# A change to a kernel

A Trainium2 kernel in Tile for eight cores. Each change is traced through the code before it is run; then its result is given, and at the end why.

## The inputs

From the reference program:

~~~python
D_MODEL = 1024
BATCH = 1
SEQ = 256
DEPTH = 2
GRID_W = 64
CTX_LEN = 256
HEAD_DIM = 64
ROPE_THETA = 10000.0
EPS = 1e-6
NEG_INF = -1e30
Q_BLOCK = 128
POOL_GROUPS = 4
POOL_GROUP_DIM = 64
POOL_DIM = POOL_GROUPS * POOL_GROUP_DIM
POOL_WINDOWS = (2, 4, 8, 16)
B_Q_HEADS = 12
B_KV_HEADS = 4
D_IN_EVEN = POOL_DIM + (B_Q_HEADS + 2 * B_KV_HEADS) * HEAD_DIM
D_MIX_EVEN = POOL_DIM + B_Q_HEADS * HEAD_DIM
C_Q_HEADS = 16
C_KV_HEADS = 4
WINDOW = 128
D_IN_ODD = (C_Q_HEADS + 2 * C_KV_HEADS) * HEAD_DIM
D_MIX_ODD = C_Q_HEADS * HEAD_DIM
PEER_HEADS = 8
PEER_NKEYS = 128
PEER_N_EXPERTS = PEER_NKEYS * PEER_NKEYS
PEER_DKEY = 256
PEER_TOPK = 16
PEER_CHUNK = 128
N_EVEN = (DEPTH + 1) // 2
N_ODD = DEPTH // 2
kernel_name = "hybrid_pool_gqa_swa_peer_dit"
_drawn_inputs = setup_float32
def setup_float32(seed: int = 0) -> dict:
    key = jax.random.key(0)
    ks = jax.random.split(key, 24)
    D = D_MODEL
    nrm = jax.random.normal
    f32 = jnp.float32
    return {
        "x": nrm(ks[0], (BATCH, SEQ, D), f32),
        "c": nrm(ks[1], (BATCH, D), f32),
        "ctx": nrm(ks[2], (BATCH, CTX_LEN, D), f32),
        "c_ctx": nrm(ks[3], (D,), f32),
        "ada_w": nrm(ks[4], (DEPTH, D, 6 * D), f32) * (0.5 * D ** -0.5),
        "ada_b": nrm(ks[5], (DEPTH, 6 * D), f32) * 0.02,
        "norm1_g": 1.0 + 0.05 * nrm(ks[6], (DEPTH, D), f32),
        "norm2_g": 1.0 + 0.05 * nrm(ks[7], (DEPTH, D), f32),
        "final_g": 1.0 + 0.05 * nrm(ks[8], (D,), f32),
        "e_w_in": nrm(ks[9], (N_EVEN, D, D_IN_EVEN), f32) * D ** -0.5,
        "e_q_norm_g": 1.0 + 0.05 * nrm(ks[10], (N_EVEN, HEAD_DIM), f32),
        "e_k_norm_g": 1.0 + 0.05 * nrm(ks[11], (N_EVEN, HEAD_DIM), f32),
        "e_pool_w": nrm(ks[12], (N_EVEN, POOL_GROUPS, POOL_GROUP_DIM, POOL_GROUP_DIM), f32) * POOL_GROUP_DIM ** -0.5,
        "e_pool_scale": 1.0 + 0.1 * nrm(ks[13], (N_EVEN, POOL_DIM), f32),
        "e_w_out": nrm(ks[14], (N_EVEN, D_MIX_EVEN, D), f32) * D_MIX_EVEN ** -0.5,
        "o_w_in": nrm(ks[15], (N_ODD, D, D_IN_ODD), f32) * D ** -0.5,
        "o_sink": nrm(ks[16], (N_ODD, C_Q_HEADS), f32) * 0.5,
        "o_w_out": nrm(ks[17], (N_ODD, D_MIX_ODD, D), f32) * D_MIX_ODD ** -0.5,
        "p_w_q": nrm(ks[18], (DEPTH, D, PEER_HEADS * PEER_DKEY), f32) * D ** -0.5,
        "p_keys1": nrm(ks[19], (DEPTH, PEER_NKEYS, PEER_DKEY // 2), f32) * (PEER_DKEY // 2) ** -0.5,
        "p_keys2": nrm(ks[20], (DEPTH, PEER_NKEYS, PEER_DKEY // 2), f32) * (PEER_DKEY // 2) ** -0.5,
        "p_u": nrm(ks[21], (DEPTH, PEER_N_EXPERTS, D), f32) * D ** -0.5,
        "p_v": nrm(ks[22], (DEPTH, PEER_N_EXPERTS, D), f32),
    }
def setup_float32(seed=0):
    import zlib
    import numpy as np
    out = dict(_drawn_inputs(seed))
    spreads = {}
    factors = {'e_q_norm_g': 3.848, 'e_k_norm_g': 4.708, 'o_sink': 32.169}
    for name, (base, spread) in spreads.items():
        noise = np.random.default_rng([zlib.crc32(name.encode()), seed]).standard_normal(out[name].shape)
        drawn = base * np.exp(spread * noise) if base else spread * noise
        out[name] = jnp.asarray(drawn.astype(out[name].dtype))
    for name, factor in factors.items():
        out[name] = (out[name] * factor).astype(out[name].dtype)
    return out
def setup_inputs():
    return {k: jnp.asarray(v).astype(jnp.bfloat16) for k, v in setup_float32(0).items()}
~~~

## The kernel

This version passes the check below. Parts that the changes do not touch are left out, as marked.

~~~python
import numpy as np
import ml_dtypes
from concourse import bass, mybir
F32 = mybir.dt.float32
F16 = mybir.dt.float16
BF = mybir.dt.bfloat16
U32 = mybir.dt.uint32
ALU = mybir.AluOpType
ACTF = mybir.ActivationFunctionType
AX = mybir.AxisListType
GROUPS = [list(range(8))]
ALL8 = ("core_a", "core_b", "hbm")
# ... lines 13 to 64 left out
    candpos = np.concatenate([
        (np.arange(4)[:, None] * 16 + np.arange(16)[None]).reshape(-1),
        (np.arange(4, 16)[:, None] * 16 + np.arange(4)[None]).reshape(-1),
    ])
    packi = np.concatenate([np.arange(128), candpos]).astype(np.uint32)
    packi = np.tile(packi[None], (128, 1))
    return rope, perm, bones, pool, mask, onehot, sel, packi
def kernel(tc, ins, outs):
    nc = tc.nc
    V, S, T, G, SP = nc.vector, nc.scalar, nc.tensor, nc.gpsimd, nc.sync
# ... lines 75 to 79 left out
    mask_d = nc.inline_tensor(mask_n.reshape(8, 32, 256).astype(bfn), name="mask_c")
    bfc_d = nc.inline_tensor(np.concatenate([np.eye(128), np.ones((128, 128))], 1).astype(bfn), name="bf_c")
    oneh_d = nc.inline_tensor(onehot_n.reshape(32, 128).astype(bfn), name="oneh_c")
    f16c_d = nc.inline_tensor(np.concatenate([np.eye(128), sel_n], 1).astype(np.float16), name="f16_c")
    packi_d = nc.inline_tensor(packi_n, name="packi_c")
    from contextlib import ExitStack
    with ExitStack() as es:
        pool = es.enter_context(tc.tile_pool(name="sb", bufs=1))
        E_ = mybir.EngineType
        es.enter_context(tc.manual_schedule(engines={E_.PE, E_.Activation, E_.DVE, E_.SP}))
        psp = es.enter_context(tc.tile_pool(name="ps", bufs=8, space=bass.MemoryType.PSUM))
        def ps(shape, dt=F32):
            return psp.tile(shape, dt, name="bank", tag="bank")
        def sb(shape, dt, name, bufs=None, tag=None):
            return pool.tile(shape, dt, name=name, tag=tag or name, bufs=bufs or 1)
        def t4(shape, dt, name):
# ... lines 96 to 101 stand in the diff
            shp[axis] = n
            return a.to_broadcast(shp)
        def gate(dma, on):
            tc.add_manual_dep(dma.ins, on.ins.name,
                              mybir.DependencyInfo(mybir.DependencyClass.Sync, mybir.DependencyReason.DATA),
                              reason="pace the prefetch")
        def gather(*sets):
            outs_ = [o for _, os_ in sets for o in os_]
            with tc.collective(replica_groups=GROUPS, shared_outs=[o[:] for o in outs_], sems=len(sets)) as cc:
                tots = []
                for sem, (pairs, _) in zip(cc.sems, sets):
                    tot = 0
                    for kind, o, i, pat in pairs:
                        tot += cc.remote_dma_broadcast_einops(o, i, remote_sem=sem, **{kind: pat})
# ... lines 116 to 122 stand in the diff
        SP.dma_start(out=cvec[:, 1, :], in_=ins["c_ctx"][:].rearrange("(p k) -> p k", k=8))
        def load_ada(l, on=None):
            t = sb([128, 8, 768], BF, f"ada{l}", tag="ab"[l] + "16")
            src = ins["ada_w"][l].rearrange("(p k) n -> p k n", k=8)
# ... lines 127 to 133 left out
        vecsB = sb([12, 128], BF, "vecsB")
        bfc = sb([128, 256], BF, "bfc")
        xin = t2([64, 1024], BF, "xin")
        SP.dma_start(out=vecsA[32:44, :], in_=ins["ada_b"][:, :].rearrange("l (c p) -> (l c) p", p=128))
        SP.dma_start(out=vecsA[0:16, :], in_=ins["norm1_g"][:, :].rearrange("l (c p) -> (l c) p", p=128))
        SP.dma_start(out=vecsA[16:32, :], in_=ins["norm2_g"][:, :].rearrange("l (c p) -> (l c) p", p=128))
        SP.dma_start(out=bfc[:], in_=bfc_d[:, :])
        SP.dma_start(out=xin[0:32, :], in_=ins["x"][0])
        SP.dma_start(out=xin[32:64, :], in_=ins["ctx"][0])
        identb, onesb = bfc[:, 0:128], bfc[:, 128:256]
# ... lines 144 to 163 stand in the diff
        G.iota(iotaA[:], pattern=[[1, 16], [0, 16]], base=0, channel_multiplier=0, allow_small_or_imprecise_dtypes=True)
        eps = sb([128, 1], F32, "eps")
        V.memset(eps[:], EPS)
# ... lines 167 to 188 left out
        def ada_mods(l, al):
            m = al[:].rearrange("p r (j s) -> p (r j) s", s=2).rearrange("p (m c) s -> p m c s", m=6)
            a1 = sb([128, 8, 2], F32, f"a1_{l}")
            a2 = sb([128, 8, 2], F32, f"a2_{l}")
            for a, mi, gi in ((a1, 1, 8 * l), (a2, 4, 16 + 8 * l)):
                V.scalar_tensor_tensor(a[:], m[:, mi], 1.0, bc(vT[:, gi:gi + 8], 2, 2), ALU.add, ALU.mult)
            return dict(sh1=m[:, 0], a1=a1[:], g1=m[:, 2], sh2=m[:, 3], a2=a2[:], g2=m[:, 5])
        vT_ps = ps([128, 44], BF)
        T.transpose(vT_ps[:], vecsA[:], identb[0:44, 0:44])
        vT = sb([128, 56], F32, "vT")
        V.tensor_copy(vT[:, 0:44], vT_ps[:])
        adap = ada_mm(ada_t)
        al0, own0 = ada_send(0, adap)
        xT = sb([128, 8, 64], F32, "xT")
        xps = ps([128, 8, 64], BF)
# ... lines 204 to 212 stand in the diff
            ln = sb([128, 64], F32, "nln")
            S.activation(ln[:, 0:nt], p[:, 0:nt], ACTF.Ln, bias=eps[:], scale=1.0 / 1024)
            rs = sb([128, 64], F32, "nrs")
            S.activation(rs[:, 0:nt], ln[:, 0:nt], ACTF.Exp, scale=-0.5)
            return rs
        def sv_(ap, nt):
            return ap.rearrange("p c (s t) -> p c s t", s=nt // 32)
        def normed(a, b, nt, name):
# ... lines 221 to 227 stand in the diff
                V.tensor_tensor(xa[:, cs, 0:nt], xa[:, cs, 0:nt], bc(rs[:, 0:nt], 1, 4), ALU.mult)
                V.tensor_tensor(sv_(h[:, cs], nt), sv_(xa[:, cs, 0:nt], nt), bc(b[:, cs, 0:ns], 3, 32), ALU.add)
            return h
        def rope_apply(src, nch, dst):
            p = ps([128, nch, 32])
            T.matmul(p[:], permf, src, start=True, stop=True)
            ra = t2([128, 10, 32], F32, "rope1")
            rb = t2([128, 10, 32], F32, "rope2")
            V.tensor_tensor(ra[:, 0:nch], src, bc(ropec[:, 0], 1, nch), ALU.mult)
            V.tensor_tensor(rb[:, 0:nch], p[:], bc(ropec[:, 1], 1, nch), ALU.mult)
            return V.tensor_tensor(dst, ra[:, 0:nch], rb[:, 0:nch], ALU.add)
        def load_u(l):
            raw = sb([128, 16, 1024], BF, f"rawU{l}", tag="big", bufs=2)
# ... lines 241 to 248 stand in the diff
            up = ps([128, 8, 128], BF)
            for c in range(8):
                T.transpose(up[:, c, :], raw[:, e, 128 * c:128 * c + 128], identb)
            if e % 2:
                S.copy(UT[:, e], up[:])
            else:
# ... lines 255 to 263 stand in the diff
            pwq = sb([128, 8, 256], BF, f"pwq{l}", tag="w4", bufs=3)
            kin = sb([128, 2, 128], BF, f"kin{l}", tag="kin")
            for d in (SP.dma_start(out=pwq[:], in_=ins["p_w_q"][l].rearrange("(c p) n -> p c n", p=128)),
                      SP.dma_start(out=kin[:, 0, :], in_=ins["p_keys1"][l]),
                      SP.dma_start(out=kin[:, 1, :], in_=ins["p_keys2"][l])):
                if on is not None:
                    gate(d, on)
            return pwq, kin
        def prep_keys(l, kin):
            kp = ps([128, 2, 128], BF)
            for h in range(2):
                T.transpose(kp[:, h, :], kin[:, h, :], identb)
            kT = sb([128, 2, 128], BF, f"kT{l}")
            V.tensor_copy(kT[:], kp[:])
            return kT
# ... lines 279 to 287 stand in the diff
        def out_proj(w, nt, g1):
            ns = nt // 32
            for c0 in (0, 4):
# ... lines 291 to 294 left out
                cs = slice(c0, c0 + 4)
                ty = t2([128, 4, 64], F32, "ty")
                V.tensor_tensor(sv_(ty[:, :, 0:nt], nt), sv_(yp[:], nt), bc(g1[:, cs, 0:ns], 3, 32), ALU.mult)
                V.tensor_tensor(xT[:, cs, 0:nt], xT[:, cs, 0:nt], ty[:, :, 0:nt], ALU.add)
# ... lines 299 to 304 stand in the diff
            qT = t2([128, 2, C, 8, 16], F16, "qT")
            qps = [ps([128, 8, NT]) for _ in range(2)]
            for i in range(2):
                for h in range(2):
                    for c in range(4):
                        qmm = T.matmul(qps[h][:], pwq[:, 4 * i + c, 128 * h:128 * h + 128], h2[i][:, :, c, :],
# ... lines 311 to 325 left out
            A = sb([128, C, 16, 8, 16], F16, f"A{l}", tag="a16")
            def dense(e):
                ap_ = ps([128, 8, NT])
# ... lines 329 to 336 stand in the diff
            spf = spk[:].bitcast(F32)
            for c in range(C):
                tmps = [sb([128, 128], F32, "mrt", bufs=2) for _ in range(2)]
# ... lines 340 to 359 left out
                for h in range(2):
                    V.max(sv[:, c + h, 8:16], tmps[h][:, 0:112])
            L = sb([128, C, 48], F16, "L")
# ... lines 363 to 368 stand in the diff
            V.tensor_copy(e16[:], eu[:])
            pu = sb([128, 2, C, 16], U32, "pu")
            svu = sv[:].bitcast(U32)
# ... lines 372 to 420 left out
            Vt = hooks["V"]()
            pend = []
            def finish_chunk(c, pr):
                ts = slice(16 * c, 16 * c + 16)
                tp = ps([128, 8, 16])
                for k in range(8):
                    T.matmul(tp[:, k, :], pr[:, 128 * k:128 * k + 128], selh, start=True, stop=True)
# ... lines 428 to 457 stand in the diff
        poolw = sb([128, 2, 64], BF, "poolw")
# ... lines 459 to 648 stand in the diff
        UT1 = sb([128, 16, 8, 128], BF, "UT1", tag="big", bufs=2)
# ... lines 650 to 671 stand in the diff
            for i in range(4):
                for par in range(2):
                    for c in range(8):
                        T.matmul(q1p[64 * par:64 * par + 64, 4 * gp + i, :], wq1v[:, c, gp, par, i, :], hT1[:, c, 0:32], start=c == 0, stop=c == 7)
# ... lines 676 to 744 stand in the diff
~~~

## The check

Each version is built for the chip and then run in the instruction-level simulator with its race detector on. The run must end, and the outputs must be finite and agree with the reference within bounds. A version can fail by a data race, a semaphore race, a deadlock, NaN or inf, wrong values, a read of memory that it has not written, or a refusal by the build. The simulator fills memory that was never written with NaN and refuses most reads of bytes that still belong to an earlier tile. Tile gives a tile its slot at its first write; tiles of one tag take their slots in the order in which the code first writes them, while other ready work may be reordered; a deadlock over slots is found when the kernel is built.

## Change 1, to the kernel above

~~~diff
--- before.py
+++ after.py
@@ -96,6 +96,10 @@
             return sb(shape, dt, name, tag="t4", bufs=8)
         def t2(shape, dt, name):
             return sb(shape, dt, name, tag="t2", bufs=8)
+        def warm(n):
+            j = ps([128, 256])
+            for _ in range(n):
+                T.matmul(j[:], identb, bfc[:], start=True, stop=True)
         def bc(ap, axis, n):
             a = ap.unsqueeze(axis)
             shp = list(a.shape)
@@ -116,7 +120,6 @@
                     tots.append(tot)
                 for sem, tot, (_, os_) in zip(cc.sems, tots, sets):
                     cc.wait_inc(sem, tot, acquire=[o[:] for o in os_])
-        pid = SP.partition_id()
         NATLOG = "natural_log_exp_and_others"
         cvec = sb([128, 2, 8], BF, "cvec")
         SP.dma_start(out=cvec[:, 0, :], in_=ins["c"][0, :].rearrange("(p k) -> p k", k=8))
@@ -144,20 +147,17 @@
         w_in = ins["e_w_in"][0].rearrange("(c p) n -> p c n", p=128)
         wk = sb([128, 8, 256], BF, "wk0", tag="w4", bufs=3)
         SP.dma_start(out=wk[:], in_=w_in[:, :, 1024:1280])
-        f32c = sb([128, 256], F32, "f32c")
-        SP.dma_start(out=f32c[:], in_=f32c_d[:, :])
-        permf, bonesf = f32c[:, 0:128], f32c[:, 128:256]
         for h in range(2):
             SP.dma_start(out=vecsB[h:h + 1, :].rearrange("a (b d) -> a b d", b=2),
                          in_=(ins["e_q_norm_g"], ins["e_k_norm_g"])[h][:, :].unsqueeze(1).to_broadcast([1, 2, 64]))
         SP.dma_start(out=vecsB[2:4, :], in_=ins["e_pool_scale"][:, :].rearrange("l (c p) -> (l c) p", p=128))
         SP.dma_start(out=vecsB[4:12, :], in_=ins["final_g"][:].rearrange("(c p) -> c p", p=128))
+        f32c = sb([128, 256], F32, "f32c")
+        SP.dma_start(out=f32c[:], in_=f32c_d[:, :])
+        permf, bonesf = f32c[:, 0:128], f32c[:, 128:256]
+        pid = SP.partition_id()
         ropec = sb([128, 2, 32], F32, "ropec")
         SP.dma_start(out=ropec[:], in_=rope_d[bass.ds(pid, 1), :, :].rearrange("o p (a t) -> (o p) a t", a=2))
-        wu = sb([128, 8, 256], BF, "wu0", tag="w4", bufs=3)
-        SP.dma_start(out=wu[:], in_=w_in[:, :, 0:256])
-        wv = sb([128, 8, 256], BF, "wv0", tag="w4", bufs=3)
-        SP.dma_start(out=wv[:], in_=w_in[:, :, 1280:1536])
         iota16 = sb([128, 128, 16], F16, "iota16")
         G.iota(iota16[:], pattern=[[1, 128], [0, 16]], base=0, channel_multiplier=0, allow_small_or_imprecise_dtypes=True)
         iotaA = sb([128, 16, 16], F16, "iotaA")
@@ -204,9 +204,10 @@
         for c in range(8):
             T.transpose(xps[:, c, :], xin[:, 128 * c:128 * c + 128], identb[0:64, 0:64])
         V.tensor_copy(xT[:], xps[:])
-        def stats(nt):
+        def stats(t0, t1):
+            nt = t1 - t0
             sq = t2([128, 8, 64], BF, "nsq")
-            S.activation(sq[:, :, 0:nt], xT[:, :, 0:nt], ACTF.Square)
+            S.activation(sq[:, :, 0:nt], xT[:, :, t0:t1], ACTF.Square)
             p = ps([128, 64])
             for c in range(8):
                 T.matmul(p[:, 0:nt], onesb, sq[:, c, 0:nt], start=c == 0, stop=c == 7)
@@ -221,7 +222,7 @@
             ns = nt // 32
             xa = t2([128, 8, 64], F32, "xa")
             V.tensor_tensor(sv_(xa[:, :, 0:nt], nt), sv_(xT[:, :, 0:nt], nt), bc(a[:, :, 0:ns], 3, 32), ALU.mult)
-            rs = stats(nt)
+            rs = stats(0, nt)
             h = sb([128, 8, nt], F16, name, tag="hT")
             for c0 in (0, 4):
                 cs = slice(c0, c0 + 4)
@@ -241,8 +242,8 @@
             UT = sb([128, 16, 8, 128], BF, f"UT{l}", tag="big", bufs=2)
             return raw, UT
         def load_u_piece(l, raw, k, on=None):
-            d = SP.dma_start(out=raw[:, 4 * k:4 * k + 4, :],
-                             in_=ins["p_u"][l, 512 * k:512 * k + 512, :].rearrange("(e p) d -> p e d", p=128))
+            d = SP.dma_start(out=raw[:, 2 * k:2 * k + 2, :],
+                             in_=ins["p_u"][l, 256 * k:256 * k + 256, :].rearrange("(e p) d -> p e d", p=128))
             if on is not None:
                 gate(d, on)
         def transpose_u(raw, UT, e):
@@ -255,9 +256,9 @@
                 V.tensor_copy(UT[:, e], up[:])
         def load_v(l, on):
             Vt = sb([128, 16, 1024], BF, f"Vt{l}", tag="big", bufs=2)
-            for k in range(4):
-                d = SP.dma_start(out=Vt[:, 4 * k:4 * k + 4, :],
-                                 in_=ins["p_v"][l, 512 * k:512 * k + 512, :].rearrange("(e p) d -> p e d", p=128))
+            for k in range(8):
+                d = SP.dma_start(out=Vt[:, 2 * k:2 * k + 2, :],
+                                 in_=ins["p_v"][l, 256 * k:256 * k + 256, :].rearrange("(e p) d -> p e d", p=128))
                 gate(d, on)
             return Vt
         def load_pq(l, on=None):
@@ -279,9 +280,10 @@
         def exchange_kv(kt, nv, cols):
             kv = sb([128, 8, 2, 64], F16, "kall", tag="h2a")
             uvall = sb([128, 4, 512], F16, "uvall", tag="h2b")
-            gather(([("repeat", kv[:].rearrange("p r g t -> p r (g t)"), kt, "R p f -> S p R f")], [kv]),
-                   ([("repeat", uvall[:, q, cols], nv[16 * q:16 * q + 16, :], "R p f -> S (R p) f") for q in range(4)], [uvall]))
-            return kv, uvall
+            gather(([("repeat", kv[:].rearrange("p r g t -> p r (g t)"), kt, "R p f -> S p R f")], [kv]))
+            def send_v():
+                gather(([("repeat", uvall[:, q, cols], nv[16 * q:16 * q + 16, :], "R p f -> S (R p) f") for q in range(4)], [uvall]))
+            return kv, uvall, send_v
         def keyview(kall, par, gp, q0, q1):
             return kall[64 * par:64 * par + 64, :, gp, 16 * q0:16 * q1].rearrange("p r (q t) -> p q r t", t=16)
         mixT = sb([128, 8, 64], F16, "mixT")
@@ -299,6 +301,7 @@
         def peer(l, NT, pwq, kT, UT, h2T, g2, hooks):
             C = NT // 16
             run = lambda k: hooks[k]() if k in hooks else None
+            run2 = lambda k, x: hooks[k](x) if k in hooks else None
             h2 = [sb([128, 8, 4, NT], F16, "h2" + x, tag="h2" + x) for x in "ab"]
             gather(*[([("repeat", h2[i][:].rearrange("p r c t -> p r (c t)"), h2T[:, 4 * i:4 * i + 4, :].rearrange("p c t -> p (c t)"),
                         "R p f -> S p R f")], [h2[i]]) for i in range(2)])
@@ -329,8 +332,8 @@
                 for c in range(8):
                     T.matmul(ap_[:], UT[:, e, c, :], h2[c // 4][:, :, c % 4, :], start=c == 0, stop=c == 7)
                 S.activation(A[:, :, e], ap_[:].rearrange("p r (c t) -> p c r t", t=16), ACTF.Gelu)
-            n1 = 8 if C == 4 else 10
-            for e in range(n1):
+            n0, n1 = (7, 10) if C == 4 else (6, 10)
+            for e in range(n0):
                 dense(e)
                 run(("dense", e))
             v = sb([128, C, 2, 16], F32, "v16")
@@ -363,6 +366,9 @@
             gx = sb([128, C, 16], F32, "gx")
             V.tensor_tensor(gx[:], sv[:], sv[:, :, 0:1].to_broadcast([128, C, 16]), ALU.subtract)
             S.activation(gx[:], gx[:], ACTF.Exp)
+            for e in range(n0, n1):
+                dense(e)
+                run(("dense", e))
             eu = sb([128, C, 2, 16], U32, "eu")
             V.tensor_scalar(eu[:], v[:].bitcast(U32), 0x7F, None, ALU.bitwise_and)
             e16 = sb([128, C, 2, 16], F16, "e16")
@@ -428,30 +434,99 @@
                 ty = t2([128, 8, 16], F32, "pty")
                 V.tensor_tensor(ty[:], tp[:], bc(g2[:, :, c // 2], 2, 16), ALU.mult)
                 V.tensor_tensor(xT[:, :, ts], xT[:, :, ts], ty[:], ALU.add)
+                run(("done", c))
             for c in range(C):
                 V.tensor_tensor(A[:, c], A[:, c], Grs[c][:].rearrange("p r e t -> p e r t"), ALU.mult)
                 vp = [ps([128, 512]) for _ in range(2)]
+                po = t2([128, 1024], F16, "pout")
                 for j in range(2):
                     for e in range(16):
                         mm = T.matmul(vp[j][:], A[:, c, e].rearrange("p r t -> p (r t)"), Vt[:, e, 512 * j:512 * j + 512],
                                       start=e == 0, stop=e == 15)
-                if ("v", c) in hooks:
-                    hooks[("v", c)](mm)
-                po = t2([128, 1024], F16, "pout")
-                S.copy(po[:, 0:512], vp[0][:])
-                S.copy(po[:, 512:1024], vp[1][:])
+                    if j == 0:
+                        run2(("v", c), mm)
+                    S.copy(po[:, 512 * j:512 * j + 512], vp[j][:])
                 pr = t2([128, 1024], F16, "prec")
                 gather(([("rearrange", pr[:], po[:], "R (S t) d -> S (R t) d")], [pr]))
                 pend.append((c, pr))
-                if len(pend) > 1:
+                if len(pend) > 2:
                     finish_chunk(*pend.pop(0))
             for p_ in pend:
                 finish_chunk(*p_)
         wq = sb([128, 8, 768], BF, "wq0", tag="b16")
-        for h in range(2):
-            gate(SP.dma_start(out=wq[:, 4 * h:4 * h + 4, :], in_=w_in[:, 4 * h:4 * h + 4, 256:1024]), own0)
+        for h in range(4):
+            d = SP.dma_start(out=wq[:, 2 * h:2 * h + 2, :], in_=w_in[:, 2 * h:2 * h + 2, 256:1024])
+            if h:
+                gate(d, own0)
+        wu = sb([128, 8, 256], BF, "wu0", tag="w4", bufs=3)
+        SP.dma_start(out=wu[:], in_=w_in[:, :, 0:256])
+        wv = sb([128, 8, 256], BF, "wv0", tag="w4", bufs=3)
+        SP.dma_start(out=wv[:], in_=w_in[:, :, 1280:1536])
+        rs = stats(0, 64)
+        xn = t2([128, 8, 64], F32, "xn")
+        V.tensor_tensor(xn[:], xT[:], bc(rs[:], 1, 8), ALU.mult)
+        warm(24)
+        m0 = ada_mods(0, al0)
+        hT = sb([128, 8, 64], F16, "hT0", tag="hT")
+        for c0 in (0, 4):
+            cs = slice(c0, c0 + 4)
+            V.tensor_tensor(sv_(xn[:, cs], 64), sv_(xn[:, cs], 64), bc(m0["a1"][:, cs], 3, 32), ALU.mult)
+            V.tensor_tensor(sv_(hT[:, cs], 64), sv_(xn[:, cs], 64), bc(m0["sh1"][:, cs], 3, 32), ALU.add)
+        vB_ps = ps([128, 12], BF)
+        T.transpose(vB_ps[:], vecsB[:], identb[0:12, 0:12])
+        V.tensor_copy(vT[:, 44:56], vB_ps[:])
+        kp_ = ps([128, 2, 64])
+        for gp in range(2):
+            for c in range(8):
+                T.matmul(kp_[:, gp, :], wk[:, c, 128 * gp:128 * gp + 128], hT[:, c, :], start=c == 0, stop=c == 7)
+        wqv = wq[:].rearrange("p c (gp par i d) -> p c gp par i d", gp=2, par=2, i=3)
+        def q_proj(gp):
+            p = ps([128, 3, 64])
+            for i in range(3):
+                for par in range(2):
+                    for c in range(8):
+                        T.matmul(p[64 * par:64 * par + 64, i, :], wqv[:, c, gp, par, i, :], hT[:, c, :], start=c == 0, stop=c == 7)
+            return p
+        qkrs = t2([128, 8, 64], F32, "qrs")
+        qsq = t2([128, 8, 64], F32, "qsq")
+        qn = t2([128, 8, 64], F32, "qn")
+        fl = lambda t, i0, i1: t[:, i0:i1].rearrange("p a t -> p (a t)")
+        def norm_ss(p, i0, i1):
+            S.activation(qsq[:, i0:i1], p[:], ACTF.Square)
+            ss = ps([128, (i1 - i0) * 64])
+            T.matmul(ss[:], bonesf, fl(qsq, i0, i1), start=True, stop=True)
+            return ss
+        def norm_fin(p, ss, i0, i1, gcol):
+            S.activation(fl(qkrs, i0, i1), ss[:], ACTF.Ln, bias=eps[:], scale=1.0 / 64)
+            S.activation(fl(qkrs, i0, i1), fl(qkrs, i0, i1), ACTF.Exp, scale=-0.5)
+            V.scalar_tensor_tensor(qn[:, i0:i1], p[:], vT[:, gcol:gcol + 1], qkrs[:, i0:i1], ALU.mult, ALU.mult)
+        kss = norm_ss(kp_, 6, 8)
+        norm_fin(kp_, kss, 6, 8, 45)
+        qp0 = q_proj(0)
+        k0 = sb([128, 2, 2, 32], F16, "k0")
+        k0i = rope_apply(qn[:, 6:8, 0:32], 2, k0[:, :, 0])
+        V.tensor_copy(k0[:, :, 1], qn[:, 6:8, 32:64])
+        uv = sb([64, 512], F16, "uv")
+        kall, uvall, send_v = exchange_kv(k0[:].rearrange("p g s t -> p (g s t)"), uv, slice(0, 512))
+        qp1 = q_proj(1)
+        qss0 = norm_ss(qp0, 0, 3)
+        qss1 = norm_ss(qp1, 3, 6)
+        uvp = ps([64, 512])
+        for j, w in enumerate((wu, wv)):
+            for c in range(8):
+                T.matmul(uvp[:, 256 * j:256 * j + 256], hT[:, c, :], w[:, c, :], start=c == 0, stop=c == 7)
+        norm_fin(qp0, qss0, 0, 3, 44)
+        norm_fin(qp1, qss1, 3, 6, 44)
+        uvi = S.copy(uv[:], uvp[:])
+        send_v()
+        qk = sb([128, 2, 6, 32], F16, "qk")
+        rope_apply(qn[:, 0:6, 0:32], 6, qk[:, 0])
+        V.tensor_copy(qk[:, 1], qn[:, 0:6, 32:64])
+        rawU, UT = load_u(0)
+        load_u_piece(0, rawU, 0, k0i)
+        load_u_piece(0, rawU, 1, k0i)
         f16c = sb([128, 144], F16, "f16c")
-        SP.dma_start(out=f16c[:], in_=f16c_d[:, :])
+        gate(SP.dma_start(out=f16c[:], in_=f16c_d[:, :]), k0i)
         identh, selh = f16c[:, 0:128], f16c[:, 128:144]
         poolc = sb([128, 2, 4, 32], F16, "poolc")
         SP.dma_start(out=poolc[:], in_=pool_d[bass.ds(pid, 1), :, :].rearrange("o p (q g t) -> (o p) q g t", q=2, g=4))
@@ -459,190 +534,149 @@
         for par in range(2):
             SP.dma_start(out=poolw[64 * par:64 * par + 64, :, :],
                          in_=ins["e_pool_w"][0].rearrange("(gp par) c d -> par c gp d", par=2)[par])
-        packi = sb([128, 240], U32, "packi")
-        SP.dma_start(out=packi[:], in_=packi_d[:, :])
-        iota1, candpos = packi[:, 0:128], packi[:, 128:240]
-        rawU, UT = load_u(0)
-        load_u_piece(0, rawU, 0)
-        rs = stats(64)
-        xn = t2([128, 8, 64], F32, "xn")
-        V.tensor_tensor(xn[:], xT[:], bc(rs[:], 1, 8), ALU.mult)
-        vB_ps = ps([128, 12], BF)
-        T.transpose(vB_ps[:], vecsB[:], identb[0:12, 0:12])
-        V.tensor_copy(vT[:, 44:56], vB_ps[:])
-        m0 = ada_mods(0, al0)
-        hT = sb([128, 8, 64], F16, "hT0", tag="hT")
-        for c0 in (0, 4):
-            cs = slice(c0, c0 + 4)
-            V.tensor_tensor(sv_(xn[:, cs], 64), sv_(xn[:, cs], 64), bc(m0["a1"][:, cs], 3, 32), ALU.mult)
-            V.tensor_tensor(sv_(hT[:, cs], 64), sv_(xn[:, cs], 64), bc(m0["sh1"][:, cs], 3, 32), ALU.add)
-        kp_ = ps([128, 2, 64])
-        for gp in range(2):
-            for c in range(8):
-                T.matmul(kp_[:, gp, :], wk[:, c, 128 * gp:128 * gp + 128], hT[:, c, :], start=c == 0, stop=c == 7)
-        uvp = ps([64, 512])
-        for j, w in enumerate((wu, wv)):
-            for c in range(8):
-                T.matmul(uvp[:, 256 * j:256 * j + 256], hT[:, c, :], w[:, c, :], start=c == 0, stop=c == 7)
-        qkrs = t2([128, 8, 64], F32, "qrs")
-        qsq = t2([128, 8, 64], F32, "qsq")
-        qn = t2([128, 8, 64], F32, "qn")
-        def head_norm(p, i0, i1, gcol):
-            f = lambda t: t[:, i0:i1].rearrange("p a t -> p (a t)")
-            S.activation(qsq[:, i0:i1], p[:], ACTF.Square)
-            ss = ps([128, (i1 - i0) * 64])
-            T.matmul(ss[:], bonesf, f(qsq), start=True, stop=True)
-            S.activation(f(qkrs), ss[:], ACTF.Ln, bias=eps[:], scale=1.0 / 64)
-            S.activation(f(qkrs), f(qkrs), ACTF.Exp, scale=-0.5)
-            V.scalar_tensor_tensor(qn[:, i0:i1], p[:], vT[:, gcol:gcol + 1], qkrs[:, i0:i1], ALU.mult, ALU.mult)
-        head_norm(kp_, 6, 8, 45)
-        uv = sb([64, 512], F16, "uv")
-        S.copy(uv[:], uvp[:])
-        k0 = sb([128, 2, 2, 32], F16, "k0")
-        V.tensor_copy(k0[:, :, 1], qn[:, 6:8, 32:64])
-        k0i = rope_apply(qn[:, 6:8, 0:32], 2, k0[:, :, 0])
-        kall, uvall = exchange_kv(k0[:].rearrange("p g s t -> p (g s t)"), uv, slice(0, 512))
-        wqv = wq[:].rearrange("p c (gp par i d) -> p c gp par i d", gp=2, par=2, i=3)
-        qp_ = ps([128, 6, 64])
-        for gp in range(2):
-            for i in range(3):
-                for par in range(2):
-                    for c in range(8):
-                        T.matmul(qp_[64 * par:64 * par + 64, 3 * gp + i, :], wqv[:, c, gp, par, i, :], hT[:, c, :], start=c == 0, stop=c == 7)
-        head_norm(qp_, 0, 6, 44)
-        qk = sb([128, 2, 6, 32], F16, "qk")
-        V.tensor_copy(qk[:, 1], qn[:, 0:6, 32:64])
-        rope_apply(qn[:, 0:6, 0:32], 6, qk[:, 0])
-        for e in range(4):
-            transpose_u(rawU, UT, e)
-        pos_ = [ps([128, 192]) for _ in range(2)]
-        def attn_scores(g):
-            gp, par = g // 2, g % 2
-            rows = slice(64 * par, 64 * par + 64)
-            Pm = t2([96, 768], F16, "Pm")
-            sm = sb([96, 8], F32, "sm", bufs=2)
-            sps = [ps([96, 512]), ps([96, 256])]
-            for s in range(2):
-                mm = T.matmul(sps[s][:], qk[rows, s, 3 * gp:3 * gp + 3, :], keyview(kall, par, gp, 2 * s, 4), start=True, stop=True)
-            for s in range(2):
-                nk = 512 - 256 * s
-                off = 512 * s
-                V.reduce_max(sm[:, 4 * s:4 * s + 1], sps[s][:], axis=AX.X)
-                V.tensor_scalar(sm[:, 4 * s + 1:4 * s + 2], sm[:, 4 * s:4 * s + 1], -0.125, None, ALU.mult)
-                S.activation(Pm[:, off:off + nk], sps[s][:], ACTF.Exp, bias=sm[:, 4 * s + 1:4 * s + 2], scale=0.125,
-                             accum_out=sm[:, 4 * s + 2:4 * s + 3])
-            for s in range(2):
-                nk = 512 - 256 * s
-                off = 512 * s
-                V.reciprocal(sm[:, 4 * s + 3:4 * s + 4], sm[:, 4 * s + 2:4 * s + 3])
-                V.tensor_scalar(Pm[:, off:off + nk], Pm[:, off:off + nk], sm[:, 4 * s + 3:4 * s + 4], None, ALU.mult)
-            return Pm, mm
-        def attn_out(g, Pm):
-            gp, par = g // 2, g % 2
-            rows = slice(64 * par, 64 * par + 64)
-            tp = ps([128, 6, 96], F16)
-            for k in range(6):
-                T.transpose(tp[:, k, :], Pm[:, 128 * k:128 * k + 128], identh[0:96, 0:96])
-            PT = t2([128, 6, 128], F16, "PT")
-            S.copy(PT[:, :, 0:96], tp[:])
-            po = pos_[gp]
-            vc = slice(256 + 64 * g, 320 + 64 * g)
-            for k in range(4):
-                T.matmul(po[rows, 0:96], uvall[:, k, vc], PT[:, k, 0:96], start=k == 0, stop=k == 3)
-            for k in range(2):
-                T.matmul(po[rows, 96:192], uvall[:, 2 + k, vc], PT[:, 4 + k, 0:96], start=k == 0, stop=k == 1)
-        def pool_branch():
-            pp = ps([128, 2, 64])
-            for g in range(4):
-                gp, par = g // 2, g % 2
-                for s in range(2):
-                    for q in range(2):
-                        T.matmul(pp[64 * par:64 * par + 64, gp, 32 * s:32 * s + 32], uvall[:, 2 * s + q, 64 * g:64 * g + 64],
-                                 poolc[:, q, g, :], start=q == 0, stop=q == 1)
-            pT = sb([128, 2, 64], F16, "pT")
-            S.copy(pT[:], pp[:])
-            for par in range(2):
-                sl = slice(64 * par, 64 * par + 64)
-                pm = ps([128, 2, 64])
-                for gp in range(2):
-                    T.matmul(pm[sl, gp, :], poolw[sl, gp, :], pT[sl, gp, :], start=True, stop=True)
-                for gp in range(2):
-                    V.tensor_scalar(mixT[sl, gp, :], pm[sl, gp, :], vT[sl, 46 + gp:47 + gp], None, ALU.mult)
-        def mix_evac(gp):
-            src = pos_[gp][:].rearrange("p (s i t) -> p s i t", s=2, i=3)
-            for s in range(2):
-                V.tensor_copy(mixT[:, 2 + 3 * gp:5 + 3 * gp, 32 * s:32 * s + 32], src[:, s])
-        P0, smm = attn_scores(0)
-        load_u_piece(0, rawU, 1, smm)
         wout = sb([128, 8, 1024], BF, "wout0", tag="c16")
         w = ins["e_w_out"][0]
-        SP.dma_start(out=wout[:, 0:2, :], in_=w[0:256, :].rearrange("(c p) n -> p c n", p=128))
+        gate(SP.dma_start(out=wout[:, 0:2, :], in_=w[0:256, :].rearrange("(c p) n -> p c n", p=128)), uvi)
         for gp in range(2):
             for par in range(2):
                 g = 2 * gp + par
                 SP.dma_start(out=wout[64 * par:64 * par + 64, 2 + 3 * gp:5 + 3 * gp, :],
                              in_=w[256 + 192 * g:448 + 192 * g, :].rearrange("(i d) n -> d i n", d=64))
+        for k in range(2, 8):
+            load_u_piece(0, rawU, k)
         pwq0, kin0 = load_pq(0)
-        load_u_piece(0, rawU, 2)
-        load_u_piece(0, rawU, 3)
-        P1, _ = attn_scores(1)
-        attn_out(0, P0)
-        P2, _ = attn_scores(2)
-        attn_out(1, P1)
-        mix_evac(0)
-        P3, _ = attn_scores(3)
-        attn_out(2, P2)
-        pool_branch()
-        attn_out(3, P3)
-        mix_evac(1)
-        for e in range(4, 8):
+        packi = sb([128, 240], U32, "packi")
+        SP.dma_start(out=packi[:], in_=packi_d[:, :])
+        iota1, candpos = packi[:, 0:128], packi[:, 128:240]
+        po0 = ps([128, 2, 192])
+        Pms, sps = [], []
+        for g in range(4):
+            gp, par = g // 2, g % 2
+            rows = slice(64 * par, 64 * par + 64)
+            if par == 0:
+                sc = ps([96, 2, 256])
+            sl_ = ps([96, 512])
+            T.matmul(sl_[:], qk[rows, 0, 3 * gp:3 * gp + 3, :], keyview(kall, par, gp, 0, 4), start=True, stop=True)
+            T.matmul(sc[:, par, :], qk[rows, 1, 3 * gp:3 * gp + 3, :], keyview(kall, par, gp, 2, 4), start=True, stop=True)
+            sps.append((sl_[:], sc[:, par, :]))
+            Pms.append(t2([96, 768], F16, "Pm"))
+        for gp in range(2):
+            sm = sb([96, 4, 4], F32, "sm", bufs=2)
+            for par in range(2):
+                for s in range(2):
+                    V.reduce_max(sm[:, 0, 2 * par + s:2 * par + s + 1], sps[2 * gp + par][s], axis=AX.X)
+            V.tensor_scalar(sm[:, 1], sm[:, 0], -0.125, None, ALU.mult)
+            for par in range(2):
+                for s in range(2):
+                    i = 2 * par + s
+                    S.activation(Pms[2 * gp + par][:, 512 * s:768 if s else 512], sps[2 * gp + par][s], ACTF.Exp,
+                                 bias=sm[:, 1, i:i + 1], scale=0.125, accum_out=sm[:, 2, i:i + 1])
+            V.reciprocal(sm[:, 3], sm[:, 2])
+            for par in range(2):
+                for s in range(2):
+                    i = 2 * par + s
+                    pm = Pms[2 * gp + par][:, 512 * s:768 if s else 512]
+                    V.tensor_scalar(pm, pm, sm[:, 3, i:i + 1], None, ALU.mult)
+        def attn_T(g):
+            tp = ps([128, 6, 96], F16)
+            for k in range(6):
+                T.transpose(tp[:, k, :], Pms[g][:, 128 * k:128 * k + 128], identh[0:96, 0:96])
+            PT = t2([128, 6, 128], F16, "PT")
+            if g % 2:
+                V.tensor_copy(PT[:, :, 0:96], tp[:])
+            else:
+                S.copy(PT[:, :, 0:96], tp[:])
+            return PT
+        def attn_PV(g, PT):
+            gp, par = g // 2, g % 2
+            rows = slice(64 * par, 64 * par + 64)
+            vc = slice(256 + 64 * g, 320 + 64 * g)
+            for k in range(4):
+                T.matmul(po0[rows, gp, 0:96], uvall[:, k, vc], PT[:, k, 0:96], start=k == 0, stop=k == 3)
+            for k in range(2):
+                T.matmul(po0[rows, gp, 96:192], uvall[:, 2 + k, vc], PT[:, 4 + k, 0:96], start=k == 0, stop=k == 1)
+        pp = ps([128, 2, 64])
+        for g in range(4):
+            gp, par = g // 2, g % 2
+            for s in range(2):
+                for q in range(2):
+                    T.matmul(pp[64 * par:64 * par + 64, gp, 32 * s:32 * s + 32], uvall[:, 2 * s + q, 64 * g:64 * g + 64],
+                             poolc[:, q, g, :], start=q == 0, stop=q == 1)
+        pT = sb([128, 2, 64], F16, "pT")
+        S.copy(pT[:], pp[:])
+        PT0 = attn_T(0)
+        for par in range(2):
+            sl = slice(64 * par, 64 * par + 64)
+            pm = ps([128, 2, 64])
+            for gp in range(2):
+                T.matmul(pm[sl, gp, :], poolw[sl, gp, :], pT[sl, gp, :], start=True, stop=True)
+            for gp in range(2):
+                V.tensor_scalar(mixT[sl, gp, :], pm[sl, gp, :], vT[sl, 46 + gp:47 + gp], None, ALU.mult)
+        PT1 = attn_T(1)
+        attn_PV(0, PT0)
+        PT2 = attn_T(2)
+        attn_PV(1, PT1)
+        PT3 = attn_T(3)
+        attn_PV(2, PT2)
+        for e in range(3):
             transpose_u(rawU, UT, e)
+        attn_PV(3, PT3)
+        for gp in range(2):
+            src = po0[:, gp, :].rearrange("p (s i t) -> p s i t", s=2, i=3)
+            for s in range(2):
+                (V.tensor_copy if s else S.copy)(mixT[:, 2 + 3 * gp:5 + 3 * gp, 32 * s:32 * s + 32], src[:, s])
         out_proj(wout, 64, m0["g1"])
+        for e in range(3, 5):
+            transpose_u(rawU, UT, e)
         h2T = normed(m0["a2"], m0["sh2"], 64, "h2T")
         kT0 = prep_keys(0, kin0)
-        for e in range(8, 16):
+        for e in range(5, 16):
             transpose_u(rawU, UT, e)
         st = {}
         def after_q0(qmm):
             st["ada"] = load_ada(1, qmm)
             st["V0"] = load_v(0, qmm)
-            w_in1 = ins["o_w_in"][0].rearrange("(c p) n -> p c n", p=128)
-            wq1 = sb([128, 8, 1024], BF, "wq1", tag="c16")
-            for h in range(2):
-                gate(SP.dma_start(out=wq1[:, 4 * h:4 * h + 4, :], in_=w_in1[:, 4 * h:4 * h + 4, 0:1024]), qmm)
-            wk1 = sb([128, 8, 256], BF, "wk1", tag="w4", bufs=3)
-            gate(SP.dma_start(out=wk1[:], in_=w_in1[:, :, 1024:1280]), qmm)
-            wv1 = sb([128, 8, 256], BF, "wv1", tag="w4", bufs=3)
-            gate(SP.dma_start(out=wv1[:], in_=w_in1[:, :, 1280:1536]), qmm)
-            st["w1"] = wq1, wk1, wv1
             maskc = sb([32, 256], BF, "maskc")
-            gate(SP.dma_start(out=maskc[:], in_=mask_d[bass.ds(pid, 1), :, :].rearrange("o p k -> (o p) k")), qmm)
+            SP.dma_start(out=maskc[:], in_=mask_d[bass.ds(pid, 1), :, :].rearrange("o p k -> (o p) k"))
             onehc = sb([32, 128], BF, "onehc")
-            gate(SP.dma_start(out=onehc[:], in_=oneh_d[:, :]), qmm)
+            SP.dma_start(out=onehc[:], in_=oneh_d[:, :])
             sinkb = sb([128, 4], BF, "sinkb")
             for i in range(4):
-                gate(SP.dma_start(out=sinkb[32 * i:32 * i + 32, :],
-                                  in_=ins["o_sink"][:, :].rearrange("o (g i) -> o i g", i=4)[:, i, :].to_broadcast([32, 4])), qmm)
+                SP.dma_start(out=sinkb[32 * i:32 * i + 32, :],
+                             in_=ins["o_sink"][:, :].rearrange("o (g i) -> o i g", i=4)[:, i, :].to_broadcast([32, 4]))
             st["attn1"] = maskc, onehc, sinkb
         def ada1_pe():
             st["adap"] = ada_mm(st["ada"])
         def ada1():
             st["al1"], mm = ada_send(1, st["adap"])
-            wout1 = sb([128, 8, 1024], BF, "wout1", tag="b16")
-            for gp in range(2):
-                for par in range(2):
-                    g = 2 * gp + par
-                    gate(SP.dma_start(out=wout1[64 * par:64 * par + 64, 4 * gp:4 * gp + 4, :],
-                                      in_=ins["o_w_out"][0, 256 * g:256 * g + 256, :].rearrange("(i d) n -> d i n", d=64)), mm)
-            st["wout1"] = wout1
-        def load_l1(mm=None):
-            raw = sb([128, 16, 1024], BF, "rawU1", tag="big", bufs=2)
-            for k in range(4):
-                load_u_piece(1, raw, k)
-            st["raw1"] = raw
-            st["pq1"] = load_pq(1)
+        def load_w1(mm):
+            w_in1 = ins["o_w_in"][0].rearrange("(c p) n -> p c n", p=128)
+            wk1 = sb([128, 8, 256], BF, "wk1", tag="w4", bufs=3)
+            gate(SP.dma_start(out=wk1[:], in_=w_in1[:, :, 1024:1280]), mm)
+            wq1 = sb([128, 8, 1024], BF, "wq1", tag="c16")
+            for h in range(4):
+                gate(SP.dma_start(out=wq1[:, 2 * h:2 * h + 2, :], in_=w_in1[:, 2 * h:2 * h + 2, 0:1024]), mm)
+            wv1 = sb([128, 8, 256], BF, "wv1", tag="w4", bufs=3)
+            gate(SP.dma_start(out=wv1[:], in_=w_in1[:, :, 1280:1536]), mm)
+            st["w1"] = wq1, wk1, wv1
+            st["raw1"] = sb([128, 16, 1024], BF, "rawU1", tag="big", bufs=2)
+        def load_u1(k0_, k1_):
+            def go(mm):
+                for k in range(k0_, k1_):
+                    load_u_piece(1, st["raw1"], k, mm)
+                if k1_ == 8:
+                    wout1 = sb([128, 8, 1024], BF, "wout1", tag="b16")
+                    for gp in range(2):
+                        for par in range(2):
+                            g = 2 * gp + par
+                            SP.dma_start(out=wout1[64 * par:64 * par + 64, 4 * gp:4 * gp + 4, :],
+                                         in_=ins["o_w_out"][0, 256 * g:256 * g + 256, :].rearrange("(i d) n -> d i n", d=64))
+                    st["wout1"] = wout1
+                    st["pq1"] = load_pq(1)
+            return go
         peer(0, 64, pwq0, kT0, UT, h2T, m0["g2"],
-             {"qmm": after_q0, "mid_pe": ada1_pe, "mid": ada1, "V": lambda: (load_l1(), st["V0"])[1]})
+             {"qmm": after_q0, "mid_pe": ada1_pe, "mid": ada1, "V": lambda: st["V0"],
+              ("v", 0): load_w1, ("v", 1): load_u1(0, 4), ("v", 2): load_u1(4, 8)})
         wq1, wk1, wv1 = st["w1"]
         maskc, onehc, sinkb = st["attn1"]
         rawU1 = st["raw1"]
@@ -650,22 +684,24 @@
         m1 = ada_mods(1, st["al1"])
         sinkf = sb([128, 4], F32, "sinkf")
         V.tensor_copy(sinkf[:], sinkb[:])
+        warm(16)
         hT1 = normed(m1["a1"], m1["sh1"], 64, "hT1")
         k1p = ps([128, 2, 64])
         for gp in range(2):
             for c in range(8):
                 T.matmul(k1p[:, gp, :], wk1[:, c, 128 * gp:128 * gp + 128], hT1[:, c, :], start=c == 0, stop=c == 7)
-        v1p = ps([64, 256])
-        for c in range(8):
-            T.matmul(v1p[:], hT1[:, c, :], wv1[:, c, :], start=c == 0, stop=c == 7)
         qk1f = t2([128, 10, 32], F32, "qk1f")
         V.tensor_copy(qk1f[:, 8:10], k1p[:, :, 0:32])
         k1 = sb([128, 2, 2, 32], F16, "k1", tag="k0")
         S.copy(k1[:, :, 1], k1p[:, :, 32:64])
         v1 = sb([64, 256], F16, "v1", tag="uv")
+        v1p = ps([64, 256])
+        for c in range(8):
+            T.matmul(v1p[:], hT1[:, c, :], wv1[:, c, :], start=c == 0, stop=c == 7)
+        rope_apply(qk1f[:, 8:10], 2, k1[:, :, 0])
         S.copy(v1[:], v1p[:])
-        rope_apply(qk1f[:, 8:10], 2, k1[:, :, 0])
-        kall, uvall = exchange_kv(k1[:].rearrange("p g s t -> p (g s t)"), v1, slice(256, 512))
+        kall, uvall, send_v = exchange_kv(k1[:].rearrange("p g s t -> p (g s t)"), v1, slice(256, 512))
+        send_v()
         q1p = ps([128, 8, 32])
         wq1v = wq1[:].rearrange("p c (gp par i d) -> p c gp par i d", gp=2, par=2, i=4)
         for gp in range(2):
@@ -676,69 +712,86 @@
         S.copy(qk1f[:, 0:8], q1p[:])
         qk1 = sb([128, 8, 32], F16, "qk1", tag="qk")
         rope_apply(qk1f[:, 0:8], 8, qk1[:])
-        pos1 = ps([128, 2, 128])
-        def attn1_scores(g):
+        po1 = ps([128, 2, 128])
+        sps, Pms = [], []
+        for g in range(4):
             gp, par = g // 2, g % 2
             rows = slice(64 * par, 64 * par + 64)
             sp = ps([128, 512])
             T.matmul(sp[:, 0:256], onehc[:], maskc[:], start=True, stop=False)
             T.matmul(sp[:, 0:256], qk1[rows, 4 * gp:4 * gp + 4, :], keyview(kall, par, gp, 0, 2), start=False, stop=True)
             T.matmul(sp[:, 256:512], qk1[rows, 4 * gp:4 * gp + 4, :], keyview(kall, par, gp, 2, 4), start=True, stop=True)
-            sm = sb([128, 8], F32, "sm1", bufs=2)
-            V.reduce_max(sm[:, 0:1], sp[:], axis=AX.X)
-            V.scalar_tensor_tensor(sm[:, 1:2], sm[:, 0:1], 0.125, sinkf[:, g:g + 1], ALU.mult, ALU.max)
-            V.tensor_scalar(sm[:, 2:3], sm[:, 1:2], -1.0, None, ALU.mult)
-            Pm = t2([128, 512], F16, "Pm1")
-            S.activation(Pm[:], sp[:], ACTF.Exp, bias=sm[:, 2:3], scale=0.125, accum_out=sm[:, 3:4])
-            S.activation(sm[:, 4:5], sinkf[:, g:g + 1], ACTF.Exp, bias=sm[:, 2:3], scale=1.0)
-            V.tensor_tensor(sm[:, 5:6], sm[:, 3:4], sm[:, 4:5], ALU.add)
-            V.reciprocal(sm[:, 6:7], sm[:, 5:6])
-            V.tensor_scalar(Pm[:], Pm[:], sm[:, 6:7], None, ALU.mult)
-            return Pm
-        def attn1_out(g, Pm):
+            sps.append(sp)
+            Pms.append(t2([128, 512], F16, "Pm1"))
+        for gp in range(2):
+            sm = sb([128, 7, 2], F32, "sm1", bufs=2)
+            sk = sinkf[:, 2 * gp:2 * gp + 2]
+            for par in range(2):
+                V.reduce_max(sm[:, 0, par:par + 1], sps[2 * gp + par][:], axis=AX.X)
+            V.scalar_tensor_tensor(sm[:, 1], sm[:, 0], 0.125, sk, ALU.mult, ALU.max)
+            V.tensor_scalar(sm[:, 2], sm[:, 1], -1.0, None, ALU.mult)
+            V.tensor_tensor(sm[:, 3], sk, sm[:, 1], ALU.subtract)
+            for par in range(2):
+                S.activation(Pms[2 * gp + par][:], sps[2 * gp + par][:], ACTF.Exp, bias=sm[:, 2, par:par + 1], scale=0.125,
+                             accum_out=sm[:, 4, par:par + 1])
+            S.activation(sm[:, 5], sm[:, 3], ACTF.Exp)
+            V.tensor_tensor(sm[:, 6], sm[:, 4], sm[:, 5], ALU.add)
+            V.reciprocal(sm[:, 6], sm[:, 6])
+            for par in range(2):
+                pm = Pms[2 * gp + par]
+                V.tensor_scalar(pm[:], pm[:], sm[:, 6, par:par + 1], None, ALU.mult)
+        def attn1_T(g):
+            tp = ps([128, 4, 128], F16)
+            for k in range(4):
+                T.transpose(tp[:, k, :], Pms[g][:, 128 * k:128 * k + 128], identh)
+            PT = t2([128, 6, 128], F16, "PT")
+            if g % 2:
+                V.tensor_copy(PT[:, 0:4, :], tp[:])
+            else:
+                S.copy(PT[:, 0:4, :], tp[:])
+            return PT
+        def attn1_PV(g, PT):
             gp, par = g // 2, g % 2
             rows = slice(64 * par, 64 * par + 64)
-            tp = ps([128, 4, 128], F16)
-            for k in range(4):
-                T.transpose(tp[:, k, :], Pm[:, 128 * k:128 * k + 128], identh)
-            PT = t2([128, 6, 128], F16, "PT")
-            S.copy(PT[:, 0:4, :], tp[:])
             vc = slice(256 + 64 * g, 320 + 64 * g)
             for k in range(4):
-                T.matmul(pos1[rows, gp, :], uvall[:, k, vc], PT[:, k, :], start=k == 0, stop=k == 3)
-        for e in range(4):
+                T.matmul(po1[rows, gp, :], uvall[:, k, vc], PT[:, k, :], start=k == 0, stop=k == 3)
+        PT0 = attn1_T(0)
+        PT1 = attn1_T(1)
+        attn1_PV(0, PT0)
+        PT2 = attn1_T(2)
+        attn1_PV(1, PT1)
+        PT3 = attn1_T(3)
+        attn1_PV(2, PT2)
+        for e in range(3):
             transpose_u(rawU1, UT1, e)
-        P0 = attn1_scores(0)
-        P1 = attn1_scores(1)
-        attn1_out(0, P0)
-        P2 = attn1_scores(2)
-        attn1_out(1, P1)
-        P3 = attn1_scores(3)
-        attn1_out(2, P2)
-        attn1_out(3, P3)
-        V.tensor_copy(mixT[:, :, 0:32], pos1[:].rearrange("p g (i t) -> p (g i) t", t=32))
-        for e in range(4, 6):
+        attn1_PV(3, PT3)
+        for gp in range(2):
+            (V.tensor_copy if gp else S.copy)(mixT[:, 4 * gp:4 * gp + 4, 0:32], po1[:, gp, :].rearrange("p (i t) -> p i t", t=32))
+        out_proj(st["wout1"], 32, m1["g1"])
+        for e in range(3, 5):
             transpose_u(rawU1, UT1, e)
-        out_proj(st["wout1"], 32, m1["g1"])
         h2T1 = normed(m1["a2"], m1["sh2"], 32, "h2T1")
         pwq1, kin1 = st["pq1"]
         kT1 = prep_keys(1, kin1)
-        for e in range(6, 16):
+        for e in range(5, 16):
             transpose_u(rawU1, UT1, e)
         def after_q1(qmm):
             st["V1"] = load_v(1, qmm)
-        peer(1, 32, pwq1, kT1, UT1, h2T1, m1["g2"], {"qmm": after_q1, "V": lambda: st["V1"]})
-        rs = stats(32)
-        xn = t2([128, 8, 64], F32, "xn")
-        V.tensor_tensor(xn[:, :, 0:32], xT[:, :, 0:32], bc(rs[:, 0:32], 1, 8), ALU.mult)
-        ob = sb([128, 8, 32], BF, "ob")
-        V.tensor_tensor(ob[:], xn[:, :, 0:32], bc(vT[:, 48:56], 2, 32), ALU.mult)
-        op = ps([32, 8, 128], BF)
-        for c in range(8):
-            T.transpose(op[:, c, :], ob[:, c, :], identb)
-        orow = t2([32, 1024], BF, "orow")
-        V.tensor_copy(orow[:], op[:].rearrange("t c p -> t (c p)"))
         oall = t4([128, 2, 1024], BF, "oall")
-        gather(([("repeat", oall[:, q, :], orow[16 * q:16 * q + 16, :], "R p f -> S (R p) f") for q in range(2)], [oall]))
-        for q in range(2):
+        def emit(q):
+            t0 = 16 * q
+            rs = stats(t0, t0 + 16)
+            xn = t2([128, 8, 16], F32, "xn")
+            V.tensor_tensor(xn[:], xT[:, :, t0:t0 + 16], bc(vT[:, 48:56], 2, 16), ALU.mult)
+            ob = sb([128, 8, 16], BF, "ob")
+            V.tensor_tensor(ob[:], xn[:], bc(rs[:, 0:16], 1, 8), ALU.mult)
+            op = ps([16, 8, 128], BF)
+            for c in range(8):
+                T.transpose(op[:, c, :], ob[:, c, :], identb)
+            orow = t2([16, 1024], BF, "orow")
+            V.tensor_copy(orow[:], op[:].rearrange("t c p -> t (c p)"))
+            gather(([("repeat", oall[:, q, :], orow[:], "R p f -> S (R p) f")], [oall[:, q, :]]))
             SP.dma_start(out=outs[0][0].rearrange("(r q t) d -> q r t d", q=2, t=16)[q], in_=oall[:, q, :])
+        peer(1, 32, pwq1, kT1, UT1, h2T1, m1["g2"],
+             {"qmm": after_q1, "V": lambda: st["V1"], ("done", 0): lambda: emit(0), ("done", 1): lambda: emit(1)})
~~~

### Trace

**Step 1. The hunks in order.**
- `warm(n)`: one `bank` tile, n matmuls, no reader.
- `pid` moves below the `f32c` load. The `f32c`, `wu`, `wv` DMAs move.
- `stats(t0, t1)`: column slice of `xT`.
- U and V loads: 8 pieces of 2 rows instead of 4 of 4 (tag `big`).
- `exchange_kv`: two collectives; the second is deferred into `send_v` (tags `h2a`, `h2b`).
- `peer`: dense split n0/n1, `run2`, `("done", c)`, per-half `S.copy` into `po`, `pend` depth 2.
- Layer 0: reordered projections, K first; Q in two banks; batched scores in `sl_` and shared `sc`; one output bank `po0`.
- Hooks: `load_w1`, `load_u1` (tags `w4`, `c16`, `b16`, `big`).
- Layer 1: `warm(16)`, batched softmax `sm1`, `po1`.
- `emit(q)`: per-half final norm, gather and store.

**Step 2. `warm`.** `T.matmul(j[:], identb, bfc[:], start=True, stop=True)` has K=128, M=128, N=256, giving 1024 B of fp32 per partition in one bank. `bfc` is loaded much earlier. `j` has only PE writers, in order, and nothing reads it. It frees after the last matmul.

**Step 3. `pid`.** The printed uses are `rope_d[bass.ds(pid, 1)...]`, `pool_d` and `mask_d`, all after the new assignment. The body of `load_ada` past its `src` line is left out. Whether it names `pid` cannot be read, and the verdict does not rest on it.

**Step 4. U and V pieces.** k=0 covers rows 0:2 and experts 0:256; k=3 covers 6:8 and 768:1024; k=7 covers 14:16 and 1792:2048. Layer 0 issues 0, 1, then `range(2, 8)`. Layer 1 issues 0..3 and 4..7. All 16 rows are written before the transposes, in code order.

**Step 5. SP order: can a gate deadlock?** `wq` pieces 1..3 wait on `own0`, which comes from `ada_send(0, adap)`, coded earlier. `wu` and `wv` follow them. `k0i` needs `wk`, `f32c`, `ropec`, all ahead of it on SP. `wout0` waits on `uvi`, which needs `wu` and `wv`, also ahead. `pwq0` takes the slot of `wk0`, last read by `kp_`. No gate waits on a load queued behind it.

**Step 6. Split exchange.** `gather(([...], [kv]))` passes one set, so one semaphore. `uv` is captured by the closure; `uvi = S.copy(uv[:], uvp[:])` precedes `send_v()`. `k0[:, :, 0]` and `k0[:, :, 1]` are both written before the K gather. Layer 1 sends columns 256:512 only, and attention there reads `256 + 64 * g` upward, so unwritten columns are not read.

**Step 7. Layer 0 norms and banks.** First writes run `kp_`, `kss`, `qp0`, rope `p`, `qp1`, `qss0`, `qss1`, `uvp`: eight banks. The second rope bank can reuse `kp_`, whose last reader is `norm_fin(kp_, ...)`. ACT order is Square K, Ln, Exp, Square `qp0`, Square `qp1`, Ln and Exp twice, `uv` copy; every input comes from PE work not waiting on a later ACT instruction. `qsq[:, 0:3]`, `[3:6]`, `[6:8]` are each written before their read. `qn` takes one PSUM input per instruction.

**Step 8. The shared `sc` bank.** `sc[:, par, :]` holds 2 × 256 fp32, exactly 2048 B. The par 0 operands start at partition 0 and the par 1 operands at 64, so two row tiles write the same bank and quadrants. The Trainium skill's PSUM page says different row tiles may not access one bank at once and that software must keep them apart. Could they overlap? PE order is `sl_`(0) N=512, `sc[:,0]` N=256, `sl_`(1) N=512, `sc[:,1]` N=256. The skill's TensorE page says MATMULs start and complete in program order. `sl_`(1) therefore starts no earlier than `sc[:,0]`, and streams 512 columns through rows 64:128. `sc[:,1]` uses those same rows and must follow them, by which time the 256-column `sc[:,0]` has streamed out. The separation comes from an intervening instruction, not a semaphore; a detector that treats row tiles as unordered could still object. For values: each write is a complete start/stop group on disjoint columns, and `start` clears bits, not data.

**Step 9. Attention slots.** Banks: four `sl_` and two `sc`, then `pp` and `tp` make eight. `pm` takes a score bank freed by the exps. Those come earlier on ACT than `S.copy(pT...)` and need only scores and DVE maxima. `po0` is first written in `attn_PV(0)`. `po0` is 1536 B, with groups opened and closed one after another. In `t2`, `Pms` follow `xin`, `nsq`, `xn`, `qsq`, `qrs`, `qn` and four rope tiles; even rotating, `Pms[3]` replaces `qn`, last read by the `qk` copy. PT tiles replace rope tiles. All are free.

**Step 10. Softmax.** `sm[:, 0]`, `[:, 2]` get all four columns before `sm[:, 1]` and the reciprocal. In layer 1, `sm[:, 3]` is sink minus max, the same quantity as the old bias form. `sm[:, 6]` is a sum, then an in-place reciprocal. Shapes are [128, 2] throughout.

**Step 11. `peer` and hooks.** C=4: dense 0..6, then 7..9 after `gx`; C=2: 0..5, then 6..9. The code for the remaining experts is left out. `load_w1` fires at chunk 0: `wk1` replaces `wu0`, `wv1` replaces `wv0`, `wq1` replaces `wout0`, all read long before. `rawU1` is first written at chunk 1, into the slot of `UT`, whose dense readers precede. `wout1` replaces `ada1`, read by `ada_mm`. `pwq1` replaces `pwq0`. In `t2` for C=4: `po0, pr0, po1, pr1, po2, pr2, pty0, po3`, then `pr3` replaces `po0`, already sent.

**Step 12. `emit`.** For C=2, `finish_chunk(0)`, `emit(0)`, `finish_chunk(1)`, `emit(1)` run after both chunk gathers. `emit(0)` reads `xT[:, :, 0:16]`, already updated; chunk 1 writes 16:32. Scaling by `final_g` then `rs` commutes up to rounding. `op` is [16, 8, 128] bf16, 2048 B. Gather q fills its own half of `oall`, whose partition 16r+t matches the store's `(r q t)` layout. The halves are disjoint.

**Step 13. Weighing.** Slots, gates and arithmetic close. The riskiest new access is `sc[:, par, :]` from two row tiles into one bank, kept apart by the 512-column `sl_` matmul between them on the second row tile. The forecast is a pass, with a reported PSUM bank conflict as the likeliest alternative.

Verdict before the run: it passes the check (chance of passing: 64 in 100).

### Result

The version failed with a data race.

~~~text
concourse.bass_interp.WorkerRaceCondition: Worker process crashed during simulation: 1 (exit code 1), 2 (exit code 1), 3 (exit code 1), 4 (exit code 1), 5 (exit code 1), 6 (exit code 1), 7 (exit code 1), 8 (exit code 1)
Worker 1 raised bass_rust.PsumBankConflict: PSUM bank conflict (core 0): PE WRITE(bank_498) and the earlier PE WRITE(bank_498) both use PSUM bank 7, partitions 0-31, and nothing orders them: the earlier instruction is PE instruction #445 and engine PE is only synchronized with PE instructions through #441. PSUM collision: two Tensor Engine matmuls from different row tiles (stationary operands at SBUF partitions 0 and 64, tiling mode 64x128) write the same PSUM bank quadrant (partitions 0-95 and 0-95) without ordering. The PE array runs different row tiles of one tiling mode concurrently; on tr [cut]
Prior Instruction I-501 :  PE Matmult out=[dt.float32@bank_498_set:[[512, 96], [1, 256]]] in=[dt.float16@kall_366_set+32:[[1024, 64], [16, 2], [128, 8], [1, 16]], dt.float16@qk_458_set+192:[[384, 64], [1, 96]]] start_tensor_calc=True stop_tensor_calc=True tile_size=(64, 128) tile_position=(0, 0) ldweights=False  layer=timed_kernel
Current Instruction I-505 :  PE Matmult out=[dt.float32@bank_498_set+256:[[512, 96], [1, 256]]] in=[dt.float16@kall_366_set+65568:[[1024, 64], [16, 2], [128, 8], [1, 16]], dt.float16@qk_458_set+24768:[[384, 64], [1, 96]]] start_tensor_calc=True stop_tensor_calc=True tile_size=(64, 128) tile_position=(64, 0) ldweights=False  update:S[PE_88]+=3 layer=timed_kernel
Prior Instruction Traceback:
File "kernel.py", line 560, in kernel
T.matmul(sc[:, par, :], qk[rows, 1, 3 * gp:3 * gp + 3, :], keyview(kall, par, gp, 2, 4), start=True, stop=True)
~~~

## Trying a fix

Step 8 found this fault and excused it. I-501 and I-505 are its par 0 and par 1 writes for gp 0, tile positions (0, 0) and (64, 0), in bank_498. For these two writes, giving each row tile its own bank is a cure; grouping `sc` by par supplies it with the same six score banks.

~~~diff
--- before.py
+++ after.py
@@ -551,13 +551,12 @@
         po0 = ps([128, 2, 192])
         Pms, sps = [], []
+        scs = [ps([96, 2, 256]) for _ in range(2)]
         for g in range(4):
             gp, par = g // 2, g % 2
             rows = slice(64 * par, 64 * par + 64)
-            if par == 0:
-                sc = ps([96, 2, 256])
             sl_ = ps([96, 512])
             T.matmul(sl_[:], qk[rows, 0, 3 * gp:3 * gp + 3, :], keyview(kall, par, gp, 0, 4), start=True, stop=True)
-            T.matmul(sc[:, par, :], qk[rows, 1, 3 * gp:3 * gp + 3, :], keyview(kall, par, gp, 2, 4), start=True, stop=True)
-            sps.append((sl_[:], sc[:, par, :]))
+            T.matmul(scs[par][:, gp, :], qk[rows, 1, 3 * gp:3 * gp + 3, :], keyview(kall, par, gp, 2, 4), start=True, stop=True)
+            sps.append((sl_[:], scs[par][:, gp, :]))
             Pms.append(t2([96, 768], F16, "Pm"))
         for gp in range(2):
~~~

`scs[0]` now receives only row tile 0 and `scs[1]` only row tile 64, each 2 × 256 fp32, or 2048 B. Score banks stay at six. Each `scs` bank now lives until the gp 1 exps, but the `sl_` banks of gp 0 free earlier, so `pm` still finds a slot. All four groups are written before any softmax read. A later fault hidden by this early stop is the main remaining risk; a pass is likelier. Chance of passing: 77 in 100.

The patched version passed the check.

The run confirms that grouping the short scores by `par` removes the reported conflict and that no other fault fails this check; the patched version was not run on a chip. The patch cures the fault. It keeps six score banks and the batched softmax, but gives up an overlap: gp 0's short-score reads now share each bank with gp 1's matmul and wait for it. No other printed place needs mending.

## Why change 1 failed

The deciding rule, in the message and on the Trainium skill's PSUM page, is that different row tiles of one tiling mode may not write one bank quadrant at once, and that software must synchronise them. Tile leaves two TensorE accesses to one bank of one tile, with no other engine's access between them, in queue order, which does not order row tiles. Disjoint columns do not help.

Before the change, `attn_scores` gave each head its own `ps([96, 512]), ps([96, 256])`, so no score tile was written from both row tiles.

On a chip, a real overlap raises `PSUM_COLLISION` or gives wrong sums. Whether this pair would overlap is not run and not settled, since the 512-column `sl_` matmul of head 1 stands between them.

The trace in hindsight. Step 8 found the exact pair and the rule, then closed it with "`sc[:,1]` uses those same rows and must follow them, by which time the 256-column `sc[:,0]` has streamed out." That replaced synchronisation with a timing estimate from stream lengths. It also noted that a detector "could still object", yet step 13 took the two writes as "kept apart" by that matmul and the forecast stayed at a pass.

The printed lines were enough: `sc = ps([96, 2, 256])` is made once per `gp`, `rows` changes by 64 with `par`, and the loop holds only PE matmuls, with no read by another engine to order them. Nearby code showed the safe form: `pm = ps([128, 2, 64])` is made inside `for par in range(2)`, one bank per row tile.

The bank order in step 7 and the `t2` slots in steps 9 and 11 hold on a recount of the printed lines, and the patched version passes with them unchanged.

To carry over. When a change packs several matmuls of K at most 64 into one PSUM tile, check that the writers of a bank quadrant that run in one tiling mode use the same row tile, or that a synchronisation stands between them; an intervening matmul of that mode and disjoint columns do not count for the checker.
